# A change to a kernel

A Trainium2 kernel in Tile for eight cores. Each change is traced through the code before it is run; then its result is given, and at the end why.

## The inputs

From the reference program:

~~~python
D_MODEL = 2048
BATCH = 1
SEQ = 256
DEPTH = 1
MIX_WIDTH = D_MODEL
CHUNK = 128
SGU_HEADS = 8
SGU_WIDTH = MIX_WIDTH // 2
SGU_HEAD_DIM = SGU_WIDTH // SGU_HEADS
RET_HEADS = 8
RET_WIDTH = MIX_WIDTH - SGU_WIDTH
RET_HEAD_DIM = RET_WIDTH // RET_HEADS
IN_WIDTH = 2 * SGU_WIDTH + 4 * RET_WIDTH
D_FF = ((8 * D_MODEL // 3 + 255) // 256) * 256
ROPE_BASE = 10000.0
EPS = 1e-6
kernel_name = "hybrid_sgu_retention_block"
_first_inputs = setup_float32
_narrow_inputs = setup_float32
_drawn_inputs = setup_float32
def setup_float32(seed: int = 0) -> dict:
    key = jax.random.key(0)
    ks = jax.random.split(key, 18)
    f = jnp.float32
    n = lambda k, shape, s: jax.random.normal(k, shape, f) * s
    return {
        "x": jax.random.normal(ks[0], (BATCH, SEQ, D_MODEL), f),
        "norm1_g": 1.0 + n(ks[1], (DEPTH, D_MODEL), 0.02),
        "w_in": n(ks[2], (DEPTH, D_MODEL, IN_WIDTH), D_MODEL ** -0.5),
        "sgu_ln_g": 1.0 + n(ks[3], (DEPTH, SGU_HEADS, SGU_HEAD_DIM), 0.02),
        "sgu_ln_b": n(ks[4], (DEPTH, SGU_HEADS, SGU_HEAD_DIM), 0.02),
        "w_spatial": n(ks[5], (DEPTH, SGU_HEADS, CHUNK, CHUNK), CHUNK ** -0.5),
        "b_spatial": 1.0 + n(ks[6], (DEPTH, SGU_HEADS, CHUNK), 0.02),
        "ret_gn_g": 1.0 + n(ks[7], (DEPTH, RET_HEADS, RET_HEAD_DIM), 0.02),
        "ret_gn_b": n(ks[8], (DEPTH, RET_HEADS, RET_HEAD_DIM), 0.02),
        "w_out": n(ks[9], (DEPTH, MIX_WIDTH, D_MODEL), MIX_WIDTH ** -0.5),
        "norm2_g": 1.0 + n(ks[10], (DEPTH, D_MODEL), 0.02),
        "w_gate": n(ks[11], (DEPTH, D_MODEL, D_FF), D_MODEL ** -0.5),
        "w_up": n(ks[12], (DEPTH, D_MODEL, D_FF), D_MODEL ** -0.5),
        "w_down": n(ks[13], (DEPTH, D_FF, D_MODEL), D_FF ** -0.5),
        "final_norm_g": 1.0 + n(ks[14], (D_MODEL,), 0.02),
    }
def setup_float32(seed=0):
    import zlib
    import numpy as np
    out = dict(_first_inputs(seed))
    spreads = {}
    factors = {'sgu_ln_g': 7.903,
     'sgu_ln_b': 7.821,
     'b_spatial': 5.05,
     'ret_gn_g': 8.0,
     'ret_gn_b': 8.0,
     'norm2_g': 5.061,
     'final_norm_g': 2.783}
    for name, (base, spread) in spreads.items():
        noise = np.random.default_rng([zlib.crc32(name.encode()), seed]).standard_normal(out[name].shape)
        drawn = base * np.exp(spread * noise) if base else spread * noise
        out[name] = __import__('jax').numpy.asarray(drawn.astype(out[name].dtype))
    for name, factor in factors.items():
        out[name] = (out[name] * factor).astype(out[name].dtype)
    return out
def setup_float32(seed=0):
    out = dict(_narrow_inputs(seed))
    wider = {'sgu_ln_g': 4.13,
     'sgu_ln_b': 4.11,
     'b_spatial': 3.97,
     'ret_gn_g': 4.27,
     'ret_gn_b': 4.52,
     'final_norm_g': 3.13}
    for name, times in wider.items():
        mean = out[name].mean()
        out[name] = (mean + times * (out[name] - mean)).astype(out[name].dtype)
    return out
def setup_float32(seed=0):
    import zlib
    import numpy as np
    out = dict(_drawn_inputs(seed))
    spreads = {}
    factors = {}
    for name, (base, spread) in spreads.items():
        noise = np.random.default_rng([zlib.crc32(name.encode()), seed]).standard_normal(out[name].shape)
        drawn = base * np.exp(spread * noise) if base else spread * noise
        out[name] = __import__('jax').numpy.asarray(drawn.astype(out[name].dtype))
    for name, factor in factors.items():
        out[name] = (out[name] * factor).astype(out[name].dtype)
    return out
def setup_inputs():
    return {k: jnp.asarray(v).astype(jnp.bfloat16) for k, v in setup_float32(0).items()}
~~~

## The kernel

This version passes the check below.

~~~python
from contextlib import ExitStack
import numpy as np
import ml_dtypes
from concourse import mybir
import concourse.bass as bass
from concourse.replica_groups import get_cc_xor_peer_info
bf = mybir.dt.bfloat16
f32 = mybir.dt.float32
AF = mybir.ActivationFunctionType
OP = mybir.AluOpType
ET = mybir.EngineType
AX = mybir.AxisListType
ALL = ("core_a", "core_b", "hbm")
HEAD = ("core_b", "hbm", "core_a")
P = 128
EPS = 1e-6
D = 2048
FF = 704
def input_shard_spec():
    return {
        "x": (None, None, "core_a"),
        "norm1_g": (None, "core_a"),
        "w_in": (None, "core_a", None),
        "sgu_ln_g": (None, HEAD, None),
        "sgu_ln_b": (None, HEAD, None),
        "w_spatial": (None, HEAD, None, None),
        "b_spatial": (None, HEAD, None),
        "ret_gn_g": (None, HEAD, None),
        "ret_gn_b": (None, HEAD, None),
        "w_out": (None, None, ALL),
        "norm2_g": (None, ALL),
        "w_gate": (None, None, ALL),
        "w_up": (None, None, ALL),
        "w_down": (None, ALL, None),
    }
def _tables():
    b16 = ml_dtypes.bfloat16
    half = 64
    inv = 1.0 / (10000.0 ** (np.arange(half, dtype=np.float32) / half))
    ang = np.arange(256, dtype=np.float32)[:, None] * inv[None, :]
    cos, sin = np.cos(ang), np.sin(ang)
    cosd = np.concatenate([cos, cos], 1)
    sind = np.concatenate([-sin, sin], 1)
    rot = np.stack([cosd, sind], 0).reshape(2, 2, 128, 128).transpose(2, 0, 1, 3).reshape(128, 512)
    heads = np.array([2 * (r % 4) + r // 4 for r in range(8)], dtype=np.float64)
    lg = np.log(1.0 - np.exp2(-5.0 - heads))
    j = np.arange(128)[:, None]
    i = np.arange(256)[None, :]
    dec = np.where(i >= j, np.exp((i - j)[None] * lg[:, None, None]), 0.0) * 128.0 ** -0.5
    tril_t = np.arange(128)[:, None] <= np.arange(128)[None, :]
    own = (np.arange(128)[:, None] % 16 == np.arange(128)[None, :] % 16).astype(np.float32)
    sel = np.zeros((128, 128))
    sel[0:8] = np.arange(8)[:, None] == np.arange(128)[None, :] // 16
    misc = np.concatenate([rot, tril_t, sel], 1)
    return misc.astype(b16), dec.astype(b16), own, np.eye(128).astype(b16)
def kernel(tc, ins, outs):
    nc = tc.nc
    sy, ac, ve, pe, gp = nc.sync, nc.scalar, nc.vector, nc.tensor, nc.gpsimd
    misc_np, dec_np, own_np, eye_np = _tables()
    misc_d = nc.inline_tensor(misc_np, name="misc_tab")
    dec_d = nc.inline_tensor(dec_np, name="dec_tab")
    own_d = nc.inline_tensor(own_np, name="own_tab")
    eye_d = nc.inline_tensor(eye_np, name="eye_tab")
    with ExitStack() as st:
        sb = st.enter_context(tc.sbuf_pool(name="sb", bufs=1))
        ps = st.enter_context(tc.tile_pool(name="ps", bufs=1, space=bass.MemoryType.PSUM))
        def T(name, shape, dt=bf):
            return sb.tile(shape, dt, name=name)
        def bank(name, b, shape, dt=f32):
            return ps.tile(shape, dt, name=name, tag=f"bank{b}", bufs=1)
        def T2(name, shape, dt=bf):
            return [T(f"{name}{t}", shape, dt) for t in range(2)]
        rec1 = T2("rec1", [P, 258])
        rec2 = T2("rec2", [P, 256])
        rec3 = T2("rec3", [P, 256])
        yg = T2("yg", [P, 8, 256])
        xg = T2("xg", [P, 8, 258])
        x1own = T2("x1own", [P, 256])
        dn0 = T("dn0", [P, 8, 256])
        dn1 = T("dn1", [P, 4, 8, 64])
        fin = T2("fin", [P, D])
        shared = [*rec1, *rec2, *rec3, *yg, *xg, *x1own, dn0, dn1, *fin]
        nsem = 6 + 2 + 2 + 2 + 1 + 4 + 2
        warm = T("warm", [P, 512])
        ve.memset(warm[:], 0.0)
        nhalf = T("nhalf", [P, 1], f32)
        ve.memset(nhalf[:], -0.5)
        ones = T("ones", [1, P])
        ve.memset(ones[:], 1.0)
        cc = st.enter_context(tc.collective(replica_groups=[list(range(8))], shared_outs=[s[:] for s in shared], sems=nsem))
        sem = iter(list(cc.sems))
        st.enter_context(tc.manual_schedule(engines={ET.PE, ET.Activation, ET.DVE, ET.SP, ET.Pool}))
        pid_v = ve.partition_id()
        aa = ve.snap(pid_v // 4)
        rows = T("rows", [8, P])
        eye = T("eye", [P, P])
        xt = T("xt", [P, 2, 1024])
        sy.dma_start(out=rows[:], in_=ins["norm1_g"].rearrange("o (k p) -> (o k) p", p=P))
        sy.dma_start(out=eye[:], in_=eye_d[:, :])
        for t in range(2):
            ac.dma_start(out=xt[:, t, :], in_=ins["x"][0, t * P:(t + 1) * P, :])
        pid = sy.partition_id()
        jj = sy.snap(pid % 4)
        win = T("win", [P, 6, 8, 256])
        wsrc = ins["w_in"].rearrange("o (k p) (g c) -> (o p) k g c", p=P, g=6)
        Q, K, VR, VS, G, U = 2, 3, 4, 1, 5, 0
        last = []
        def load(out, in_, chain=None):
            i = sy.dma_start(out=out, in_=in_)
            last.append(i)
            return i
        def load_win(g):
            load(win[:, g], wsrc[:, :, g, bass.ds(jj * 256, 256)])
        misc = T("misc", [P, 768])
        rot = misc[:, 0:512].rearrange("p (s t d) -> p s t d", s=2, t=2)
        tril = misc[:, 512:640]
        sel = misc[0:8, 640:768]
        dec = T("dec", [P, 256])
        ws_raw = T("ws_raw", [P, P])
        bc = {n: T(n, [P, P]) for n in ("sgu_ln_g", "sgu_ln_b", "ret_gn_g", "ret_gn_b")}
        bsp = T("bsp", [1, P])
        n2rows = T("n2rows", [2, P])
        wout = T("wout", [P, 16, 256])
        wo_src = ins["w_out"].rearrange("o (k p) c -> (o p) k c", p=P)
        xres = T("xres", [P, 2, 256])
        own = T("own", [P, P], f32)
        g8 = T("g8", [8, 256])
        wgu = T("wgu", [P, 16, 2 * FF])
        wg_src = ins["w_gate"].rearrange("o (k p) c -> (o p) k c", p=P)
        wu_src = ins["w_up"].rearrange("o (k p) c -> (o p) k c", p=P)
        wd = T("wd", [P, 6, D])
        def load_bc(n):
            load(bc[n][:], ins[n][0, 0:1, :].to_broadcast([P, P]))
        load_win(Q)
        load_win(K)
        load(misc[:], misc_d[:, :])
        load_win(VR)
        load(ws_raw[:], ins["w_spatial"][0, 0])
        load_win(VS)
        load(dec[:], dec_d[bass.ds(pid, 1), :, :].rearrange("o p i -> (o p) i"))
        load_bc("sgu_ln_g")
        load_win(G)
        load_bc("sgu_ln_b")
        load(bsp[:], ins["b_spatial"][0, 0:1, :])
        load_win(U)
        load_bc("ret_gn_g")
        load_bc("ret_gn_b")
        for q in range(4):
            load(wout[:, 4 * q:4 * q + 4], wo_src[:, 4 * q:4 * q + 4])
        load(xres[:], ins["x"].rearrange("o (t p) c -> (o p) t c", p=P)[:, :, bass.ds(jj * 256, 256)])
        load(n2rows[:], ins["norm2_g"].rearrange("o (k p) -> (o k) p", p=P))
        for k in range(0, 16, 2):
            load(wgu[:, k:k + 2, 0:FF], wg_src[:, k:k + 2, :])
            load(wgu[:, k:k + 2, FF:], wu_src[:, k:k + 2, :])
            if k == 2:
                load(own[:], own_d[:, :])
                load(g8[:], ins["final_norm_g"].rearrange("(r c) -> r c", c=256))
        for f in range(6):
            n = 128 if f < 5 else 64
            load(wd[0:n, f, :], ins["w_down"][0, f * P:f * P + n, :])
        def rsqrt(out, in_):
            gp.tensor_tensor(out=out, in0=in_, in1=nhalf[:, 0:out.shape[1]], op=OP.pow)
        def keep_warm(b, n, w=512):
            a = bank(f"warm{nc.next_id() if hasattr(nc, 'next_id') else len(last)}_{b}_{n}", b, [P, 512])
            for _ in range(n):
                pe.matmul(a[:, 0:w], lhsT=warm[:, 0:P], rhs=warm[:, 0:w], start=True, stop=True)
        def swap(dst, pay):
            s = next(sem)
            for arm in tc.SwitchCoreId([ET.Pool], n=128):
                r = arm.logical % 8
                info = get_cc_xor_peer_info(arm.logical, 4, node_id_4=arm.node_id_4)
                cc.remote_dma(dst[:], pay[:, 1 - r // 4], remote_sem=s, pid=info.peer_pid,
                              routing_id=info.peer_routing_id, dma_engine_mask=info.peer_dma_mask)
                cc.wait_inc(s, bin(info.peer_dma_mask).count("1"), acquire=[dst[:]])
        def spread(dst, src, **kw):
            s = next(sem)
            inc = cc.remote_dma_broadcast_einops(dst, src, remote_sem=s, **kw)
            cc.wait_inc(s, inc, acquire=[dst])
        def mine(pay, n=256):
            return pay[:, bass.ds(aa, 1), 0:n].rearrange("p o c -> p (o c)")
        keep_warm(7, 6)
        g1 = T("g1", [P, 8])
        prow = bank("prow", 4, [P, 8], bf)
        pe.transpose(out=prow[:], in_=rows[:], identity=eye[0:8, 0:8])
        ve.tensor_copy(out=g1[:], in_=prow[:])
        ssq = T("ssq", [P, 2], f32)
        xT = T2("xT", [P, 8, P])
        junk = T("junk", [P, 1024])
        for t in range(2):
            for h in range(2):
                px = bank(f"px{t}{h}", 2 * t + h, [P, 4, P], bf)
                for k in range(4):
                    pe.transpose(out=px[:, k], in_=xt[:, t, (4 * h + k) * P:(4 * h + k + 1) * P], identity=eye[:])
                ve.tensor_tensor(out=xT[t][:, 4 * h:4 * h + 4], in0=px[:],
                                 in1=g1[:, 4 * h:4 * h + 4].unsqueeze(2).to_broadcast([P, 4, P]), op=OP.mult)
            ac.activation(out=junk[:], in_=xt[:, t, :], func=AF.Square, accum_out=ssq[:, t:t + 1])
        pay1 = T2("pay1", [P, 2, 258])
        pay2 = T2("pay2", [P, 2, 256])
        pay3 = T2("pay3", [P, 2, 256])
        hl = T("hl", [P, 2, 2])
        ve.tensor_copy(out=hl[:, :, 0], in_=ssq[:])
        ve.tensor_tensor(out=hl[:, :, 1], in0=ssq[:], in1=hl[:, :, 0], op=OP.subtract)
        for t in range(2):
            ve.tensor_copy(out=pay1[t][:, :, 256:258], in_=hl[:, t:t + 1, :].to_broadcast([P, 2, 2]))
        nproj = [0]
        def proj(g, t, pay, slot, eng=ac):
            a = bank(f"pj{g}{t}", nproj[0] % 6, [P, 256])
            nproj[0] += 1
            for k in range(8):
                pe.matmul(a[:], lhsT=xT[t][:, k], rhs=win[:, g, k, :], start=(k == 0), stop=(k == 7))
            o = pay[:, :, slot * P:(slot + 1) * P]
            i = a[:].rearrange("p (h c) -> p h c", h=2)
            if eng is ac:
                ac.copy(out=o, in_=i)
            else:
                ve.tensor_copy(out=o, in_=i)
        rr = T2("rr", [P, 1], f32)
        r2 = T2("r2", [P, 1], f32)
        tot = T2("tot", [P, 1], f32)
        sqk = T2("sqk", [P, 2, P])
        t1_ = T2("t1_", [P, 2, P])
        t2_ = T2("t2_", [P, 2, P])
        qk = T2("qk", [P, 2, P])
        qkT = T2("qkT", [P, 2, P])
        sc = T2("sc", [P, 256])
        svv = T2("svv", [P, 2, P])
        vn = T2("vn", [P, P])
        on = T2("on", [P, P])
        sgu = T2("sgu", [P, 2, P])
        sl = T2("sl", [P, P])
        y = T2("y", [P, 2, P])
        yT = T2("yT", [P, 256])
        def rotary(t):
            ve.tensor_tensor(out=tot[t][:], in0=rec1[t][:, 256:257], in1=rec1[t][:, 257:258], op=OP.add)
            ve.tensor_tensor(out=tot[t][:], in0=tot[t][:], in1=ssq[:, t:t + 1], op=OP.add)
            ve.tensor_scalar(out=tot[t][:], in0=tot[t][:], scalar1=1.0 / D, scalar2=EPS, op0=OP.mult, op1=OP.add)
            rsqrt(rr[t][:], tot[t][:])
            ve.tensor_tensor(out=sqk[t][:].rearrange("p a c -> p (a c)"), in0=mine(pay1[t]), in1=rec1[t][:, 0:256], op=OP.add)
            ve.tensor_tensor(out=t1_[t][:], in0=sqk[t][:], in1=rot[:, 0, t].unsqueeze(1).to_broadcast([P, 2, P]), op=OP.mult)
            ve.tensor_tensor(out=t2_[t][:, :, 0:64], in0=sqk[t][:, :, 64:128],
                             in1=rot[:, 1, t, 0:64].unsqueeze(1).to_broadcast([P, 2, 64]), op=OP.mult)
            ve.tensor_tensor(out=t2_[t][:, :, 64:128], in0=sqk[t][:, :, 0:64],
                             in1=rot[:, 1, t, 64:128].unsqueeze(1).to_broadcast([P, 2, 64]), op=OP.mult)
            ve.tensor_tensor(out=qk[t][:], in0=t1_[t][:], in1=t2_[t][:], op=OP.add)
            ve.tensor_tensor(out=r2[t][:], in0=rr[t][:], in1=rr[t][:], op=OP.mult)
        def qk_transpose(t):
            pq = bank(f"pq{t}", 6, [P, 2, P], bf)
            for a in range(2):
                pe.transpose(out=pq[:, a], in_=qk[t][:, a], identity=eye[:])
            ve.tensor_copy(out=qkT[t][:], in_=pq[:])
        psc = {}
        def scores(t):
            p = bank(f"psc{t}", 7, [P, 256])
            for u in range(t + 1):
                pe.matmul(p[:, u * P:(u + 1) * P], lhsT=qkT[u][:, 1], rhs=qkT[t][:, 0], start=True, stop=True)
            for u in range(t + 1):
                ve.scalar_tensor_tensor(out=sc[t][:, u * P:(u + 1) * P], in0=p[:, u * P:(u + 1) * P], scalar=r2[u][:],
                                        in1=dec[:, (t - u) * P:(t - u + 1) * P], op0=OP.mult, op1=OP.mult)
        po = {}
        def retain(t):
            po[t] = bank(f"po{t}", 6, [P, P])
            for u in range(t + 1):
                pe.matmul(po[t][:], lhsT=sc[t][:, u * P:(u + 1) * P], rhs=svv[u][:, 0], start=(u == 0), stop=(u == t))
        def values(t):
            ve.tensor_tensor(out=svv[t][:].rearrange("p a c -> p (a c)"), in0=mine(pay2[t]), in1=rec2[t][:], op=OP.add)
        def norm_stats(name, t, src):
            stt = T(f"{name}_st{t}", [P, 6], f32)
            mv = T(f"{name}_mv{t}", [P, 2], f32)
            v = T(f"{name}_v{t}", [P, 1], f32)
            k = T(f"{name}_k{t}", [P, 1], f32)
            ve.bn_stats(out=stt[:], in_=src)
            ve.bn_aggr(out=mv[:], in_=stt[:])
            ve.tensor_scalar(out=v[:], in0=mv[:, 1:2], scalar1=r2[t][:], scalar2=EPS, op0=OP.mult, op1=OP.add)
            rsqrt(k[:], v[:])
            ve.tensor_tensor(out=k[:], in0=k[:], in1=rr[t][:], op=OP.mult)
            return mv, k
        def spatial_norm(t):
            mv, k = norm_stats("ln", t, svv[t][:, 1])
            ve.tensor_scalar(out=vn[t][:], in0=svv[t][:, 1], scalar1=mv[:, 0:1], scalar2=k[:], op0=OP.subtract, op1=OP.mult)
            ve.tensor_tensor(out=vn[t][:], in0=vn[t][:], in1=bc["sgu_ln_g"][:], op=OP.mult)
        pmx = {}
        def mix(t):
            pmx[t] = bank(f"pmx{t}", 7, [P, P])
            pe.matmul(pmx[t][:], lhsT=ones[:, 0:P] if False else bsp[:], rhs=ones[:], start=True, stop=False)
            pe.matmul(pmx[t][:], lhsT=wsT[:], rhs=bc["sgu_ln_b"][:], start=False, stop=False)
            pe.matmul(pmx[t][:], lhsT=wsT[:], rhs=vn[t][:], start=False, stop=True)
        def group_norm(t):
            mv, k = norm_stats("gn", t, po[t][:])
            ve.tensor_scalar(out=on[t][:], in0=po[t][:], scalar1=mv[:, 0:1], scalar2=k[:], op0=OP.subtract, op1=OP.mult)
            ve.tensor_tensor(out=on[t][:], in0=on[t][:], in1=bc["ret_gn_g"][:], op=OP.mult)
            ve.tensor_tensor(out=on[t][:], in0=on[t][:], in1=bc["ret_gn_b"][:], op=OP.add)
        def gates(t):
            ve.tensor_tensor(out=sgu[t][:].rearrange("p a c -> p (a c)"), in0=mine(pay3[t]), in1=rec3[t][:], op=OP.add)
            ac.activation(out=sl[t][:], in_=sgu[t][:, 0], func=AF.Silu, scale=rr[t][:])
            ve.scalar_tensor_tensor(out=y[t][:, 0], in0=sgu[t][:, 1], scalar=rr[t][:], in1=pmx[t][:], op0=OP.mult, op1=OP.mult)
            ve.tensor_tensor(out=y[t][:, 1], in0=on[t][:], in1=sl[t][:], op=OP.mult)
        def gather_y(t):
            py = bank(f"py{t}", 6, [P, 256], bf)
            for a in range(2):
                pe.transpose(out=py[:, a * P:(a + 1) * P], in_=y[t][:, a], identity=eye[:])
            ac.copy(out=yT[t][:, 0:P], in_=py[:, 0:P])
            ve.tensor_copy(out=yT[t][:, P:256], in_=py[:, P:256])
            spread(yg[t][:], yT[t][:], repeat="R p f -> S p R f")
        proj(Q, 0, pay1[0], 0)
        proj(Q, 1, pay1[1], 0)
        proj(K, 0, pay1[0], 1)
        swap(rec1[0], pay1[0])
        proj(VR, 0, pay2[0], 0)
        proj(K, 1, pay1[1], 1)
        swap(rec1[1], pay1[1])
        proj(VS, 0, pay2[0], 1)
        swap(rec2[0], pay2[0])
        pws = bank("pws", 6, [P, P], bf)
        pe.transpose(out=pws[:], in_=ws_raw[:], identity=eye[:])
        wsT = T("wsT", [P, P])
        ve.tensor_tensor(out=wsT[:], in0=pws[:], in1=tril, op=OP.mult)
        proj(VR, 1, pay2[1], 0)
        rotary(0)
        qk_transpose(0)
        proj(G, 0, pay3[0], 0)
        scores(0)
        proj(U, 0, pay3[0], 1)
        swap(rec3[0], pay3[0])
        values(0)
        retain(0)
        spatial_norm(0)
        proj(VS, 1, pay2[1], 1)
        swap(rec2[1], pay2[1])
        mix(0)
        group_norm(0)
        proj(G, 1, pay3[1], 0)
        rotary(1)
        gates(0)
        gather_y(0)
        proj(U, 1, pay3[1], 1)
        swap(rec3[1], pay3[1])
        qk_transpose(1)
        scores(1)
        values(1)
        retain(1)
        spatial_norm(1)
        mix(1)
        group_norm(1)
        gates(1)
        gather_y(1)
        pn2 = bank("pn2", 5, [P, 2], bf)
        pe.transpose(out=pn2[:], in_=n2rows[:], identity=eye[0:2, 0:2])
        g2 = T("g2", [P, 2], f32)
        ve.tensor_copy(out=g2[:], in_=pn2[:])
        x1b = T2("x1b", [P, 256])
        payx = T2("payx", [P, 258])
        sx = T2("sx", [P, 1], f32)
        hr = [(h % 2) * 4 + h // 2 for h in range(8)]
        for t in range(2):
            pp = bank(f"pout{t}", 1 + 2 * t, [P, 256])
            for k in range(16):
                pe.matmul(pp[:], lhsT=yg[t][:, hr[k % 8], (k // 8) * P:(k // 8 + 1) * P], rhs=wout[:, k, :],
                          start=(k == 0), stop=(k == 15))
            ve.tensor_tensor(out=x1b[t][:], in0=pp[:], in1=xres[:, t], op=OP.add)
            ac.activation(out=junk[:, 0:256], in_=x1b[t][:], func=AF.Square, accum_out=sx[t][:])
            pxx = bank(f"pxx{t}", 2 * t, [P, 256], bf)
            for m in range(2):
                pe.transpose(out=pxx[:, m * P:(m + 1) * P], in_=x1b[t][:, m * P:(m + 1) * P], identity=eye[:])
            for m in range(2):
                ve.tensor_scalar(out=payx[t][:, m * P:(m + 1) * P], in0=pxx[:, m * P:(m + 1) * P], scalar1=g2[:, m:m + 1],
                                 scalar2=None, op0=OP.mult)
            ve.tensor_copy(out=payx[t][:, 256:257], in_=sx[t][:])
            ve.tensor_tensor(out=payx[t][:, 257:258], in0=sx[t][:], in1=payx[t][:, 256:257], op=OP.subtract)
            spread(xg[t][:], payx[t][:], repeat="R p f -> S p R f")
        for t in range(2):
            spread(x1own[t][:], x1b[t][:], rearrange="R (S t) c -> S (R t) c")
        gu = [[bank(f"gu{t}{c}", (4, 5, 6, 7, 0, 2)[3 * t + c], [P, 512]) for c in range(3)] for t in range(2)]
        rf = T2("rf", [P, 1], f32)
        fs = T2("fs", [P, 1], f32)
        def gate_up(t, k):
            for c in range(3):
                w = min(512, 2 * FF - c * 512)
                pe.matmul(gu[t][c][:, 0:w], lhsT=xg[t][:, k // 2, (k % 2) * P:(k % 2 + 1) * P],
                          rhs=wgu[:, k, c * 512:c * 512 + w], start=(k == 0), stop=(k == 15))
        for t in range(2):
            ve.tensor_reduce(out=fs[t][:], in_=xg[t][:, :, 256:258], axis=AX.XY, op=OP.add)
            ve.tensor_scalar(out=fs[t][:], in0=fs[t][:], scalar1=1.0 / D, scalar2=EPS, op0=OP.mult, op1=OP.add)
            rsqrt(rf[t][:], fs[t][:])
        LAG = 4
        for i in range(16 + LAG):
            if i < 16:
                gate_up(0, i)
            if i >= LAG:
                gate_up(1, i - LAG)
        sg = T2("sg", [P, FF])
        at = T2("at", [P, FF])
        aT = T2("aT", [P, 6, P])
        gfin = T("gfin", [P, 256])
        def activate(t):
            ac.activation(out=sg[t][:, 0:512], in_=gu[t][0][:], func=AF.Silu, scale=rf[t][:])
            ac.activation(out=sg[t][:, 512:FF], in_=gu[t][1][:, 0:192], func=AF.Silu, scale=rf[t][:])
            ve.scalar_tensor_tensor(out=at[t][:, 0:320], in0=gu[t][1][:, 192:512], scalar=rf[t][:], in1=sg[t][:, 0:320], op0=OP.mult, op1=OP.mult)
            ve.scalar_tensor_tensor(out=at[t][:, 320:FF], in0=gu[t][2][:, 0:384], scalar=rf[t][:], in1=sg[t][:, 320:FF], op0=OP.mult, op1=OP.mult)
        def transpose_a(t):
            pa = bank(f"pa{t}", 1, [P, 6, P], bf)
            for f in range(6):
                n = 128 if f < 5 else 64
                pe.transpose(out=pa[0:n, f], in_=at[t][:, f * P:f * P + n], identity=eye[:])
            ve.tensor_copy(out=aT[t][:, 0:3], in_=pa[:, 0:3])
            ac.copy(out=aT[t][:, 3:5], in_=pa[:, 3:5])
            ac.copy(out=aT[t][0:64, 5], in_=pa[0:64, 5])
        def down(t, n, b):
            a = bank(f"dp{t}{n}", b, [P, 512])
            for f in range(6):
                r = 128 if f < 5 else 64
                pe.matmul(a[:], lhsT=aT[t][0:r, f], rhs=wd[0:r, f].rearrange("p (g n c) -> p g n c", g=8, n=4)[:, :, n],
                          start=(f == 0), stop=(f == 5))
            return a[:].rearrange("p (g c) -> p g c", g=8)
        def both(out, in_):
            ac.copy(out=out[:, 0:4], in_=in_[:, 0:4])
            ve.tensor_copy(out=out[:, 4:8], in_=in_[:, 4:8])
        def finish(t, pf):
            sf = T(f"sf{t}", [P, 1], f32)
            vf = T(f"vf{t}", [P, 1], f32)
            kf = T(f"kf{t}", [P, 1], f32)
            of = T(f"of{t}", [P, 256])
            ac.activation(out=junk[:, 0:256], in_=pf[:], func=AF.Square, accum_out=sf[:])
            pt = bank(f"pt{t}", 1, [P, 1])
            pe.matmul(pt[:], lhsT=own[:], rhs=sf[:], start=True, stop=True)
            ve.tensor_scalar(out=vf[:], in0=pt[:], scalar1=1.0 / D, scalar2=EPS, op0=OP.mult, op1=OP.add)
            rsqrt(kf[:], vf[:])
            ve.scalar_tensor_tensor(out=of[:], in0=pf[:], scalar=kf[:], in1=gfin[:], op0=OP.mult, op1=OP.mult)
            spread(fin[t][:].rearrange("p (g c) -> p g c", g=8), of[:], repeat="R (g t) c -> S (R t) g c", sizes={"g": 8, "t": 16})
            sy.dma_start(out=outs[0][0, t * P:(t + 1) * P, :], in_=fin[t][:])
        activate(0)
        transpose_a(0)
        pgf = bank("pgf", 3, [P, 256])
        pe.matmul(pgf[:], lhsT=sel, rhs=g8[:], start=True, stop=True)
        activate(1)
        ac.copy(out=gfin[:], in_=pgf[:])
        pd0 = T("pd0", [P, 8, 256])
        banks = [4, 5, 6, 3, 7, 0, 2, 4]
        for n in range(4):
            o = down(0, n, banks[n])
            (ac.copy if n % 2 == 0 else ve.tensor_copy)(out=pd0[:, :, n * 64:(n + 1) * 64], in_=o)
            if n == 1:
                transpose_a(1)
        spread(dn0[:], pd0[:], rearrange="R (S t) g c -> S (g t) R c")
        pf1 = bank("pf1", 6, [P, 256])
        for n in range(4):
            o = down(1, n, banks[4 + n])
            pd = T(f"pd1{n}", [P, 8, 64])
            both(pd, o)
            spread(dn1[:, n], pd[:], rearrange="R (S t) g c -> S (g t) R c")
            if n == 2:
                pf0 = bank("pf0", 5, [P, 256])
                pe.matmul(pf0[:], lhsT=eye[:], rhs=x1own[0][:], start=True, stop=False)
                for r in range(8):
                    pe.matmul(pf0[:], lhsT=eye[:], rhs=dn0[:, r], start=False, stop=(r == 7))
                finish(0, pf0)
        for n in range(4):
            pe.matmul(pf1[:, n * 64:(n + 1) * 64], lhsT=eye[:], rhs=x1own[1][:, n * 64:(n + 1) * 64], start=True, stop=False)
            for r in range(8):
                pe.matmul(pf1[:, n * 64:(n + 1) * 64], lhsT=eye[:], rhs=dn1[:, n, r], start=False, stop=(r == 7))
        finish(1, pf1)
~~~

## The check

Each version is built for the chip and then run in the instruction-level simulator with its race detector on. The run must end, and the outputs must be finite and agree with the reference within bounds. A version can fail by a data race, a semaphore race, a deadlock, NaN or inf, wrong values, a read of memory that it has not written, or a refusal by the build. The simulator fills memory that was never written with NaN and refuses most reads of bytes that still belong to an earlier tile. Tile gives a tile its slot at its first write; tiles of one tag take their slots in the order in which the code first writes them, while other ready work may be reordered; a deadlock over slots is found when the kernel is built.

## Change 1, to the kernel above

~~~diff
--- before.py
+++ after.py
@@ -81,6 +81,7 @@
         fin = T2("fin", [P, D])
         shared = [*rec1, *rec2, *rec3, *yg, *xg, *x1own, dn0, dn1, *fin]
         nsem = 6 + 2 + 2 + 2 + 1 + 4 + 2
+        ac.preload_act_table(AF.Silu)
         warm = T("warm", [P, 512])
         ve.memset(warm[:], 0.0)
         nhalf = T("nhalf", [P, 1], f32)
@@ -104,13 +105,17 @@
         win = T("win", [P, 6, 8, 256])
         wsrc = ins["w_in"].rearrange("o (k p) (g c) -> (o p) k g c", p=P, g=6)
         Q, K, VR, VS, G, U = 2, 3, 4, 1, 5, 0
-        last = []
-        def load(out, in_, chain=None):
-            i = sy.dma_start(out=out, in_=in_)
-            last.append(i)
-            return i
+        held = {}
+        def after(event, dma):
+            held.setdefault(event, []).append(dma)
+        def happened(event, ins_):
+            for d in held.pop(event, ()):
+                tc.add_manual_dep(d.ins, ins_.ins.name, mybir.DependencyInfo(
+                    mybir.DependencyClass.Sync, mybir.DependencyReason.SCHED_ONLY), reason=event)
+        def load(out, in_):
+            return sy.dma_start(out=out, in_=in_)
         def load_win(g):
-            load(win[:, g], wsrc[:, :, g, bass.ds(jj * 256, 256)])
+            return load(win[:, g], wsrc[:, :, g, bass.ds(jj * 256, 256)])
         misc = T("misc", [P, 768])
         rot = misc[:, 0:512].rearrange("p (s t d) -> p s t d", s=2, t=2)
         tril = misc[:, 512:640]
@@ -133,35 +138,39 @@
             load(bc[n][:], ins[n][0, 0:1, :].to_broadcast([P, P]))
         load_win(Q)
         load_win(K)
+        load_win(VR)
         load(misc[:], misc_d[:, :])
-        load_win(VR)
+        load_win(VS)
         load(ws_raw[:], ins["w_spatial"][0, 0])
-        load_win(VS)
         load(dec[:], dec_d[bass.ds(pid, 1), :, :].rearrange("o p i -> (o p) i"))
-        load_bc("sgu_ln_g")
-        load_win(G)
-        load_bc("sgu_ln_b")
+        after("k0", load_win(G))
+        load_win(U)
+        for n in ("sgu_ln_g", "sgu_ln_b", "ret_gn_g", "ret_gn_b"):
+            load_bc(n)
         load(bsp[:], ins["b_spatial"][0, 0:1, :])
-        load_win(U)
-        load_bc("ret_gn_g")
-        load_bc("ret_gn_b")
         for q in range(4):
-            load(wout[:, 4 * q:4 * q + 4], wo_src[:, 4 * q:4 * q + 4])
+            i = load(wout[:, 4 * q:4 * q + 4], wo_src[:, 4 * q:4 * q + 4])
+            if q == 2:
+                after("u0", i)
         load(xres[:], ins["x"].rearrange("o (t p) c -> (o p) t c", p=P)[:, :, bass.ds(jj * 256, 256)])
         load(n2rows[:], ins["norm2_g"].rearrange("o (k p) -> (o k) p", p=P))
+        wgu_gate = {0: "y0", 1: "y1", 2: "x0", 4: "x1"}
         for k in range(0, 16, 2):
-            load(wgu[:, k:k + 2, 0:FF], wg_src[:, k:k + 2, :])
-            load(wgu[:, k:k + 2, FF:], wu_src[:, k:k + 2, :])
-            if k == 2:
-                load(own[:], own_d[:, :])
-                load(g8[:], ins["final_norm_g"].rearrange("(r c) -> r c", c=256))
+            for h, src in enumerate((wg_src, wu_src)):
+                i = load(wgu[:, k:k + 2, h * FF:(h + 1) * FF], src[:, k:k + 2, :])
+                if k + h in wgu_gate:
+                    after(wgu_gate[k + h], i)
+        load(own[:], own_d[:, :])
+        load(g8[:], ins["final_norm_g"].rearrange("(r c) -> r c", c=256))
         for f in range(6):
             n = 128 if f < 5 else 64
             load(wd[0:n, f, :], ins["w_down"][0, f * P:f * P + n, :])
         def rsqrt(out, in_):
             gp.tensor_tensor(out=out, in0=in_, in1=nhalf[:, 0:out.shape[1]], op=OP.pow)
+        nwarm = [0]
         def keep_warm(b, n, w=512):
-            a = bank(f"warm{nc.next_id() if hasattr(nc, 'next_id') else len(last)}_{b}_{n}", b, [P, 512])
+            nwarm[0] += 1
+            a = bank(f"warm{nwarm[0]}", b, [P, 512])
             for _ in range(n):
                 pe.matmul(a[:, 0:w], lhsT=warm[:, 0:P], rhs=warm[:, 0:w], start=True, stop=True)
         def swap(dst, pay):
@@ -203,17 +212,14 @@
         for t in range(2):
             ve.tensor_copy(out=pay1[t][:, :, 256:258], in_=hl[:, t:t + 1, :].to_broadcast([P, 2, 2]))
         nproj = [0]
-        def proj(g, t, pay, slot, eng=ac):
-            a = bank(f"pj{g}{t}", nproj[0] % 6, [P, 256])
+        def proj(g, t, pay, slot):
+            a = bank(f"pj{g}{t}", nproj[0] % 4, [P, 256])
             nproj[0] += 1
             for k in range(8):
                 pe.matmul(a[:], lhsT=xT[t][:, k], rhs=win[:, g, k, :], start=(k == 0), stop=(k == 7))
             o = pay[:, :, slot * P:(slot + 1) * P]
             i = a[:].rearrange("p (h c) -> p h c", h=2)
-            if eng is ac:
-                ac.copy(out=o, in_=i)
-            else:
-                ve.tensor_copy(out=o, in_=i)
+            return ac.copy(out=o, in_=i)
         rr = T2("rr", [P, 1], f32)
         r2 = T2("r2", [P, 1], f32)
         tot = T2("tot", [P, 1], f32)
@@ -258,34 +264,36 @@
                                         in1=dec[:, (t - u) * P:(t - u + 1) * P], op0=OP.mult, op1=OP.mult)
         po = {}
         def retain(t):
-            po[t] = bank(f"po{t}", 6, [P, P])
+            po[t] = bank(f"po{t}", 4, [P, P])
             for u in range(t + 1):
                 pe.matmul(po[t][:], lhsT=sc[t][:, u * P:(u + 1) * P], rhs=svv[u][:, 0], start=(u == 0), stop=(u == t))
         def values(t):
             ve.tensor_tensor(out=svv[t][:].rearrange("p a c -> p (a c)"), in0=mine(pay2[t]), in1=rec2[t][:], op=OP.add)
+        nst = {}
         def norm_stats(name, t, src):
             stt = T(f"{name}_st{t}", [P, 6], f32)
             mv = T(f"{name}_mv{t}", [P, 2], f32)
             v = T(f"{name}_v{t}", [P, 1], f32)
             k = T(f"{name}_k{t}", [P, 1], f32)
+            nst[name, t] = mv, k
             ve.bn_stats(out=stt[:], in_=src)
             ve.bn_aggr(out=mv[:], in_=stt[:])
             ve.tensor_scalar(out=v[:], in0=mv[:, 1:2], scalar1=r2[t][:], scalar2=EPS, op0=OP.mult, op1=OP.add)
             rsqrt(k[:], v[:])
+        def spatial_norm(t):
+            mv, k = nst["ln", t]
             ve.tensor_tensor(out=k[:], in0=k[:], in1=rr[t][:], op=OP.mult)
-            return mv, k
-        def spatial_norm(t):
-            mv, k = norm_stats("ln", t, svv[t][:, 1])
             ve.tensor_scalar(out=vn[t][:], in0=svv[t][:, 1], scalar1=mv[:, 0:1], scalar2=k[:], op0=OP.subtract, op1=OP.mult)
             ve.tensor_tensor(out=vn[t][:], in0=vn[t][:], in1=bc["sgu_ln_g"][:], op=OP.mult)
         pmx = {}
         def mix(t):
-            pmx[t] = bank(f"pmx{t}", 7, [P, P])
-            pe.matmul(pmx[t][:], lhsT=ones[:, 0:P] if False else bsp[:], rhs=ones[:], start=True, stop=False)
+            pmx[t] = bank(f"pmx{t}", 5, [P, P])
+            pe.matmul(pmx[t][:], lhsT=bsp[:], rhs=ones[:], start=True, stop=False)
             pe.matmul(pmx[t][:], lhsT=wsT[:], rhs=bc["sgu_ln_b"][:], start=False, stop=False)
             pe.matmul(pmx[t][:], lhsT=wsT[:], rhs=vn[t][:], start=False, stop=True)
         def group_norm(t):
-            mv, k = norm_stats("gn", t, po[t][:])
+            mv, k = nst["gn", t]
+            ve.tensor_tensor(out=k[:], in0=k[:], in1=rr[t][:], op=OP.mult)
             ve.tensor_scalar(out=on[t][:], in0=po[t][:], scalar1=mv[:, 0:1], scalar2=k[:], op0=OP.subtract, op1=OP.mult)
             ve.tensor_tensor(out=on[t][:], in0=on[t][:], in1=bc["ret_gn_g"][:], op=OP.mult)
             ve.tensor_tensor(out=on[t][:], in0=on[t][:], in1=bc["ret_gn_b"][:], op=OP.add)
@@ -299,45 +307,49 @@
             for a in range(2):
                 pe.transpose(out=py[:, a * P:(a + 1) * P], in_=y[t][:, a], identity=eye[:])
             ac.copy(out=yT[t][:, 0:P], in_=py[:, 0:P])
-            ve.tensor_copy(out=yT[t][:, P:256], in_=py[:, P:256])
+            happened(f"y{t}", ve.tensor_copy(out=yT[t][:, P:256], in_=py[:, P:256]))
             spread(yg[t][:], yT[t][:], repeat="R p f -> S p R f")
         proj(Q, 0, pay1[0], 0)
         proj(Q, 1, pay1[1], 0)
-        proj(K, 0, pay1[0], 1)
+        happened("k0", proj(K, 0, pay1[0], 1))
         swap(rec1[0], pay1[0])
-        proj(VR, 0, pay2[0], 0)
         proj(K, 1, pay1[1], 1)
         swap(rec1[1], pay1[1])
+        proj(VR, 0, pay2[0], 0)
+        rotary(0)
         proj(VS, 0, pay2[0], 1)
         swap(rec2[0], pay2[0])
+        qk_transpose(0)
         pws = bank("pws", 6, [P, P], bf)
         pe.transpose(out=pws[:], in_=ws_raw[:], identity=eye[:])
         wsT = T("wsT", [P, P])
         ve.tensor_tensor(out=wsT[:], in0=pws[:], in1=tril, op=OP.mult)
         proj(VR, 1, pay2[1], 0)
-        rotary(0)
-        qk_transpose(0)
+        rotary(1)
+        scores(0)
         proj(G, 0, pay3[0], 0)
-        scores(0)
-        proj(U, 0, pay3[0], 1)
-        swap(rec3[0], pay3[0])
         values(0)
+        norm_stats("ln", 0, svv[0][:, 1])
         retain(0)
-        spatial_norm(0)
+        norm_stats("gn", 0, po[0][:])
         proj(VS, 1, pay2[1], 1)
         swap(rec2[1], pay2[1])
+        qk_transpose(1)
+        spatial_norm(0)
+        happened("u0", proj(U, 0, pay3[0], 1))
+        swap(rec3[0], pay3[0])
         mix(0)
+        scores(1)
         group_norm(0)
         proj(G, 1, pay3[1], 0)
-        rotary(1)
         gates(0)
-        gather_y(0)
+        values(1)
+        norm_stats("ln", 1, svv[1][:, 1])
         proj(U, 1, pay3[1], 1)
         swap(rec3[1], pay3[1])
-        qk_transpose(1)
-        scores(1)
-        values(1)
+        gather_y(0)
         retain(1)
+        norm_stats("gn", 1, po[1][:])
         spatial_norm(1)
         mix(1)
         group_norm(1)
@@ -365,7 +377,7 @@
                 ve.tensor_scalar(out=payx[t][:, m * P:(m + 1) * P], in0=pxx[:, m * P:(m + 1) * P], scalar1=g2[:, m:m + 1],
                                  scalar2=None, op0=OP.mult)
             ve.tensor_copy(out=payx[t][:, 256:257], in_=sx[t][:])
-            ve.tensor_tensor(out=payx[t][:, 257:258], in0=sx[t][:], in1=payx[t][:, 256:257], op=OP.subtract)
+            happened(f"x{t}", ve.tensor_tensor(out=payx[t][:, 257:258], in0=sx[t][:], in1=payx[t][:, 256:257], op=OP.subtract))
             spread(xg[t][:], payx[t][:], repeat="R p f -> S p R f")
         for t in range(2):
             spread(x1own[t][:], x1b[t][:], rearrange="R (S t) c -> S (R t) c")
~~~

### Trace

1. The hunks, in order.
   - `ac.preload_act_table(AF.Silu)` is added before `warm`.
   - `last` goes. `held`, `after` and `happened` come, and `load` and `load_win` return the DMA.
   - The SP loads are reordered, with gates k0, u0, y0, y1, x0, x1. `own` and `g8` move behind all `wgu` loads. `keep_warm` names its bank tile by `nwarm`.
   - `proj` loses `eng`, returns the copy, and cycles 4 banks instead of 6.
   - `po` moves from bank 6 to 4, `pmx` from 7 to 5. `norm_stats` stores `mv, k` in `nst`, and the `rr` product moves into `spatial_norm` and `group_norm`.
   - The phase order of the two halves changes. `gather_y`, the `proj` calls K0 and U0 and the `payx` op signal events.

2. Preload: it names no tile of the kernel and stands first on ACT. The Trainium skill's ScalarE page says that a table load copies a backing set into the active tables, so it touches neither SBUF tiles nor PSUM here. Later activations keep their own functions. How the call is built is not printed.

3. Names: `proj` is never called with `eng`, `load` never with `chain`, and `last` was otherwise read only by `keep_warm`, which now uses `nwarm`. `keep_warm(7, 6)` is called once. The new dictionary reads are checked in step 7.

4. Does a gate make SP wait for something that needs a load behind it? SP order is Q, K, VR, misc, VS, ws_raw, dec, G(k0), U, four bc loads, bsp, wout0, wout1, wout2(u0), wout3, xres, n2rows, wgu0 gate(y0), wgu0 up(y1), wgu2 gate(x0), wgu2 up, wgu4 gate(x1), the rest, own, g8, wd.
   - k0 is the ACT copy of K0: it needs win K, xt, rows, eye, all ahead of G.
   - u0 is the copy of U0. PE work ahead of it reads win Q, K, VR, VS, G, U, ws_raw, and through DVE misc and dec; all are ahead of wout2.
   - y0 and y1 need also the bc rows and bsp, ahead of wout.
   - x0 and x1 need wout0 to wout3, xres and n2rows, ahead of wgu0; neither reads `wgu`.
   Key arithmetic: k + h is 0, 1, 2, 3, 4, 5, and so on, so 3 and 5 are ungated and keys 0, 1, 2, 4 are met once each. Every event has a `happened`.

5. Should `add_manual_dep(d.ins, ins_.ins.name, ...)` run the other way, the copies would wait for the DMAs: K0's copy for G, U0's for wout2, y0 for wgu0, and so on up to x1 for wgu4. None of those DMAs would then wait on compute, so that reading has no cycle either. The edge only adds an order; data edges still come from the tile accesses.

6. PSUM slots, one per bank.
   - Projections in code order: Q0 0, Q1 1, K0 2, K1 3, VR0 0, VS0 1, VR1 2, G0 3, VS1 0, U0 1, G1 2, U1 3. Each tile's only reader is the ACT copy directly after it, before the next tile of that bank. Banks 0 to 3 were first `px`, read by the `xT` products.
   - Bank 4: prow, po0, po1, gu00. po0's last reader is `group_norm(0)`, ahead of `retain(1)` in code; po1's is `group_norm(1)`, ahead of gate_up.
   - Bank 5: pmx0, pmx1, pn2, gu01. pmx0 is read by `gates(0)` before `mix(1)`; pmx1 by `gates(1)` before pn2.
   - Bank 6: pq0, pws, pq1, py0, py1, each evacuated right after its transposes, then gu02.
   - Bank 7: warm, psc0, psc1, gu10.
   - pout takes 1 and 3, pxx 0 and 2, after U0, U1, VS1, G1.
   No tile's last reader stands after the next first write of its bank. Two groups in one bank never overlap, so the clearing of written-bits by a first matmul does no harm; within po1, start is on u=0 only.

7. Are values defined before use in the new order? `rotary(0)` follows both rec1 swaps and produces rr0, r2_0, qk0. `qk_transpose(0)` follows. `rotary(1)` precedes `qk_transpose(1)`. `scores(0)` reads r2[0], qkT[0]; `values(0)` follows the rec2[0] swap and precedes `norm_stats("ln", 0, ...)` and `retain(0)`. `po[0]` exists when "gn" 0 takes it. `spatial_norm(0)` finds `nst["ln", 0]` and gives vn0 ahead of `mix(0)`; wsT precedes it. `scores(1)` stands after `qk_transpose(1)` and reads qkT[0], qkT[1], r2[0], r2[1]. `group_norm(0)` then `gates(0)`, after the rec3[0] swap and `mix(0)`. The second half keeps the same chain: values, ln, retain, gn, spatial_norm, mix, group_norm, gates. No read comes ahead of its writer.

8. Is the arithmetic kept? k was rsqrt(var·r2+eps) and then times rr inside `norm_stats`; now the product is the first line of each consumer, once for "ln" and once for "gn". One `k` tile per name and t, so nothing is multiplied twice. The Pool pow to DVE product edge is a tracked tile access.

9. Can Pool block itself? Its order is swap rec1[0], rec1[1], pow rr0, swap rec2[0], pow rr1, pow ln0, pow gn0, swap rec2[1], swap rec3[0], pow ln1, swap rec3[1], spread yg0, pow gn1, swaps done, spread yg1.
   - swap rec2[1] needs VR1 and VS1. PE reaches VS1 after retain(0), which needs scores(0) and svv0: Pool work already passed.
   - swap rec3[0] needs G0 and U0; PE passes qk_transpose(1), which needs qk[1] from rotary(1), whose DVE chain needs rec1[1]; DVE on its way reads po0 and svv0 only.
   - pow ln1 needs values(1), which DVE reaches after gates(0); that needs rec3[0], already waited for, and k from gn0, passed.
   - swap rec3[1] needs U1's ACT copy, behind gates(0)'s Silu on ACT, whose sgu0 is a DVE add after rec3[0]. G1's copy precedes it.
   - spread yg0 needs y0, from `gates(0)`; it does not need gn1.
   All cores run this order, so a peer's wait closes too.

10. Semaphores: `next(sem)` is drawn once per transfer, 6 swaps in a new but core-independent order (rec2[1] still before rec3[1]), then the spreads; 19 in all against nsem 19. Each semaphore serves one wait, so no two increments meet one wait.

11. Neighbours: each slice of a pay tile is written once, and a swap follows both of its projections: rec1[1] after Q1 and K1, rec2[0] after VR0 and VS0, rec3[1] after G1 and U1. `own` and `g8` are read only in `finish` and pgf, by which PE waits on the loads as tile accesses. SBUF gains no tile.

12. Weighing. No fault followed. The riskiest new access is the gated SP queue against compute, closed by the load order in step 4; next is po0 in bank 4 kept alive over VS1 to U0, closed by `group_norm(0)` standing before `retain(1)`. What remains is how the builder takes an edge to a later instruction and the preload call. The forecast is a pass.

Verdict before the run: it passes the check (chance of passing: 84 in 100).

### Result

The version passed the check.

## Why change 1 passed

A near version deadlocked:

~~~text
concourse.bass_interp.DeadlockException: Deadlock detected!
Tile pq1_1451 (needed by I-1452, InstMatmult from kernel.py::255) is waiting for a slot of tag 'bank6' of pool 'ps' (bufs=1); all of that tag's slots are held by po0_1174.
If the tiles on a line above must be live at the same time, raise bufs= for their tag or give some of them another tag.
Core 0, ins I-171, InstDMACopy from kernel.py::116 deadlocked waiting for instruction I-1467, InstTensorCopy from kernel.py::222 to complete in instruction I-171
Core 0, ins I-172, InstDMACopy from kernel.py::116 deadlocked waiting for instruction I-171, InstDMACopy from kernel.py::116 to start in instruction I-172
[cut]
~~~

From that version to this one:

~~~diff
--- before.py
+++ after.py
@@ -214,5 +214,5 @@
         nproj = [0]
         def proj(g, t, pay, slot):
-            a = bank(f"pj{g}{t}", nproj[0] % 6, [P, 256])
+            a = bank(f"pj{g}{t}", nproj[0] % 4, [P, 256])
             nproj[0] += 1
             for k in range(8):
@@ -265,5 +265,5 @@
         po = {}
         def retain(t):
-            po[t] = bank(f"po{t}", 6, [P, P])
+            po[t] = bank(f"po{t}", 4, [P, P])
             for u in range(t + 1):
                 pe.matmul(po[t][:], lhsT=sc[t][:, u * P:(u + 1) * P], rhs=svv[u][:, 0], start=(u == 0), stop=(u == t))
@@ -288,5 +288,5 @@
         pmx = {}
         def mix(t):
-            pmx[t] = bank(f"pmx{t}", 7, [P, P])
+            pmx[t] = bank(f"pmx{t}", 5, [P, P])
             pe.matmul(pmx[t][:], lhsT=bsp[:], rhs=ones[:], start=True, stop=False)
             pe.matmul(pmx[t][:], lhsT=wsT[:], rhs=bc["sgu_ln_b"][:], start=False, stop=False)
~~~

The easiest place to break was the PSUM slot reuse after the phases were reordered. `qk_transpose(1)` now stands between `retain(0)` and `group_norm(0)`, so po0 is live while pq1 is first written.

`po[t] = bank(f"po{t}", 4, [P, P])` keeps them apart: ahead of gate_up, bank 6 then holds only pq0, pws, pq1, py0, py1, each evacuated at once.

In the near version po stood in bank 6. The message says pq1 waits for a slot of tag bank6 held by po0. po0's last reader is the `on` product in `group_norm(0)`, which stands on DVE behind the copy of pq1, so neither can go on.

The rule comes from Tile: with `bufs=1` one slot per tag, and under `manual_schedule` code order on each listed engine. I-171 is likely the gated `wout` load waiting on the `proj` copy I-1467, a consequence.

The `pmx` hunk removes the same cycle from bank 7: with pmx left there, psc1 in `scores(1)` would wait for pmx0, which `gates(0)` reads later on DVE (not run). In the starting kernel `group_norm(0)` and `gates(0)` came before `qk_transpose(1)` and `scores(1)`. By code order the `% 4` hunk is not needed against this cycle (not run).

On a chip. No chip run of this version is shown, and a pass in the simulator leaves that open.

The trace in hindsight. The forecast was right. Step 6 decided it, by comparing each bank's last reader with the next first write.

Step 9 is false in two places. "rec3[0], already waited for" is wrong: `wait_inc` executes nothing on Pool by default; this core's later reads and writes of the acquired buffer wait, here the DVE add in `gates(0)`. "DVE on its way reads po0 and svv0 only" is wrong: `rotary(1)` precedes `values(0)` and `retain(0)`, so up to qk[1] DVE reads neither. No cycle follows from the corrected order. Step 10's "no two increments meet one wait" is also false as written: the wait of each broadcast takes the increments of all eight senders. What holds is that each semaphore serves one transfer, so the increments of two transfers never meet one wait.

Step 5 left the edge direction open; the message shows a DMA waiting for the copy. Step 2 rested on the unprinted preload builder; the pass settles that it builds.

To carry over. When phases are reordered over single-slot PSUM tags, list for each tag the first write of the next tile and the last reader of the previous one in the new code order. Under `manual_schedule`, a reader that stands behind that write's own consumer on the same listed engine closes a cycle.
